# A change to a kernel

A Trainium2 kernel in raw Bass. Each change is traced through the code before it is run; then its result is given, and at the end why.

## The inputs

From the reference program:

~~~python
D_MODEL = 1024
BATCH = 1
SEQ = 256
DEPTH = 2
MIX = D_MODEL
A_WIDTH = MIX // 2
M_WIDTH = MIX - A_WIDTH
A_HEADS = 4
A_DH = A_WIDTH // (2 * A_HEADS)
A_DV = 2 * A_DH
M_HEADS = 4
M_DH = M_WIDTH // M_HEADS
CONV_K = 4
CHUNK = 64
Q_BLOCK = 128
N_BUCKETS = 32
MAX_DIST = 128
D_FF = (7 * D_MODEL) // 2
N_EXPERTS = 8
TOP_K = 2
EPS = 1e-6
IN_SIZES = (A_WIDTH, A_WIDTH, A_WIDTH, M_WIDTH, M_WIDTH, M_WIDTH, M_WIDTH, M_HEADS, M_HEADS)
IN_W = sum(IN_SIZES)
IN_SPLITS = tuple(int(s) for s in np.cumsum(IN_SIZES)[:-1])
kernel_name = "hymba_diffattn_mlstm_moe_trunk"
F32 = jnp.float32
_drawn_inputs = setup_inputs
def setup_inputs(seed: int = 0) -> dict:
    key = jax.random.key(seed)
    ks = jax.random.split(key, 24)
    n_dense = (DEPTH + 1) // 2
    n_moe = DEPTH // 2
    D = D_MODEL
    nrm = jax.random.normal
    gate_b = jnp.stack([
        0.1 * nrm(ks[8], (DEPTH, M_HEADS), F32),
        jnp.linspace(3.0, 6.0, M_HEADS, dtype=F32)[None, :] + 0.1 * nrm(ks[9], (DEPTH, M_HEADS), F32),
    ], axis=1)
    return {
        "x": nrm(ks[0], (BATCH, SEQ, D), F32),
        "c": nrm(ks[1], (BATCH, D), F32),
        "rel_bias": 0.5 * nrm(ks[2], (N_BUCKETS, A_HEADS), F32),
        "ada_w": 0.5 * D ** -0.5 * nrm(ks[3], (DEPTH, D, 6 * D), F32),
        "ada_b": 0.02 * nrm(ks[4], (DEPTH, 6 * D), F32),
        "norm_g": 1.0 + 0.05 * nrm(ks[5], (DEPTH, 4, D), F32),
        "w_in": D ** -0.5 * nrm(ks[6], (DEPTH, D, IN_W), F32),
        "gate_b": gate_b,
        "conv_w": CONV_K ** -0.5 * nrm(ks[10], (DEPTH, CONV_K, 2 * M_WIDTH), F32),
        "conv_b": 0.02 * nrm(ks[11], (DEPTH, 2 * M_WIDTH), F32),
        "lam_vec": 0.1 * nrm(ks[12], (DEPTH, 4, A_DH), F32),
        "attn_norm_g": 1.0 + 0.05 * nrm(ks[13], (DEPTH, A_DV), F32),
        "mlstm_norm_g": 1.0 + 0.05 * nrm(ks[14], (DEPTH, M_WIDTH), F32),
        "w_out": MIX ** -0.5 * nrm(ks[15], (DEPTH, MIX, D), F32),
        "ffn_w1": D ** -0.5 * nrm(ks[16], (n_dense, D, D_FF), F32),
        "ffn_w3": D ** -0.5 * nrm(ks[17], (n_dense, D, D_FF), F32),
        "ffn_w2": D_FF ** -0.5 * nrm(ks[18], (n_dense, D_FF, D), F32),
        "router_w": D ** -0.5 * nrm(ks[19], (n_moe, D, N_EXPERTS), F32),
        "moe_w1": D ** -0.5 * nrm(ks[20], (n_moe, N_EXPERTS, D, D_FF), F32),
        "moe_w3": D ** -0.5 * nrm(ks[21], (n_moe, N_EXPERTS, D, D_FF), F32),
        "moe_w2": D_FF ** -0.5 * nrm(ks[22], (n_moe, N_EXPERTS, D_FF, D), F32),
    }
def setup_inputs(seed=0):
    import zlib
    import numpy as np
    out = dict(_drawn_inputs(seed))
    spreads = {}
    factors = {'conv_b': 5.485}
    for name, (base, spread) in spreads.items():
        noise = np.random.default_rng([zlib.crc32(name.encode()), seed]).standard_normal(out[name].shape)
        drawn = base * np.exp(spread * noise) if base else spread * noise
        out[name] = jnp.asarray(drawn.astype(out[name].dtype))
    for name, factor in factors.items():
        out[name] = (out[name] * factor).astype(out[name].dtype)
    return out
~~~

## The kernel

This version passes the check below. Parts that the changes do not touch are left out, as marked.

~~~python
import math
from contextlib import ExitStack
import numpy as np
import concourse.bass as bass
from concourse import mybir
F32 = mybir.dt.float32
F32R = mybir.dt.float32r
I32 = mybir.dt.int32
U32 = mybir.dt.uint32
ACT = mybir.ActivationFunctionType
ALU = mybir.AluOpType
AX = mybir.AxisListType.X
P = 128
S = 256
NT = S // P
D = 1024
KT = D // P
L = 2
H = 4
DH = 64
DFF = 3584
NE = 8
NC = 512
# ... lines 24 to 29 left out
SPLIT = 4
QW = 1024
GROUPS = [("gate", 0), ("up", 0)]
for _c in range(1, NCH):
    GROUPS += [("gate", _c), ("up", _c), ("down", _c - 1)]
GROUPS += [("down", NCH - 1)]
PASS_Q = 4 * len(GROUPS)
# ... lines 37 to 51 stand in the diff
    for n in range(4):
        for q in range(4):
            yield ("ada", 0, n), q
    for l in range(L):
# ... lines 56 to 63 left out
        if l == 0:
# ... lines 65 to 71 stand in the diff
PLAN = list(plan())
RAW_AT, SPLIT_AT = {}, {}
# ... lines 74 to 77 left out
RAW_MOE, SPLIT_MOE = len(RAW_AT), len(SPLIT_AT)
# ... lines 79 to 101 left out
def trunk(nc, x, c, rel_bias, ada_w, ada_b, norm_g, w_in, gate_b, conv_w, conv_b, lam_vec, attn_norm_g,
          mlstm_norm_g, w_out, ffn_w1, ffn_w3, ffn_w2, router_w, moe_w1, moe_w3, moe_w2, tables, out):
    with ExitStack() as ctx:
# ... lines 105 to 107 left out
        def sem(name):
            if name not in sems:
                sems[name] = ctx.enter_context(nc.semaphore(name))
            return sems[name]
# ... lines 112 to 119 left out
        xn = sb("xn", [P, NT, D])
        K = sb("K", [P, 1536])
        grow = sb("grow", [P, 3, D])
        biasT = sb("biasT", [P, H, S])
        colT = sb("colT", [P, 3, P])
        cact = sb("cact", [P, KT])
# ... lines 126 to 138 left out
        ident, negm, before, iota, ones = (K[:, i * P:(i + 1) * P] for i in range(5))
# ... lines 140 to 150 left out
        aqT, akT = part(2048, H, S), part(3072, H, S)
        av, mv, so = part(4096, NT, NC), part(5120, NT, NC), part(6144, NT, NC)
# ... lines 153 to 156 left out
        pr = part(8960, 2, 2, 384)
        aT = part(10496, 2, 384)
        grows = area[0:H, 8960:8960 + 8 * S].rearrange("p (a b) -> p a b", a=8)
# ... lines 160 to 166 stand in the diff
        ytmp0 = part(6144, D)
# ... lines 168 to 175 left out
        ye_sb = part(2048, D)
# ... lines 177 to 179 left out
        combT = part(4608, S)
# ... lines 181 to 195 left out
        PS = ctx.enter_context(nc.psum_tensor("PS", [P, 8, 512], F32))
# ... lines 197 to 207 left out
        def hidden_source(w1, w3, w2, n, q):
            what, ch = GROUPS[n]
# ... lines 210 to 216 left out
        moe_extra = [part(at, QW) for at in (4864, 5888, 7680, 8704, 9728, 10752, 11776)]
# ... lines 218 to 223 stand in the diff
                self.chunks_before = chunks_before
            def _v(self, base, per):
                base += per * NE * self.round
# ... lines 227 to 233 left out
            def split(self, q):
                if self.e is None:
                    return SPLIT_AT[("ffn", 0, q // 4), q % 4] + 1
                return self._v(SPLIT_MOE + q + 1, PASS_Q)
            def split_static(self, q):
                return (SPLIT_AT[("ffn", 0, 0), 0] if self.e is None else SPLIT_MOE) + q
            def chunk(self, ch):
                return self._v(self.chunks_before + ch + 1, NCH)
            def expert(self, n=1):
                return self._v(n, 1)
# ... lines 244 to 256 left out
        def _(sync):
# ... lines 258 to 262 left out
            def expert_load(e, q, free):
                w1, w3, w2 = (w[0, bass.ds(e, 1)].rearrange("o a b -> (o a) b") for w in (moe_w1, moe_w3, moe_w2))
                what = GROUPS[q // 4][0]
# ... lines 266 to 276 left out
                            sync.wait_ge(sem("hT_lo_done"), TURNS)
# ... lines 278 to 298 left out
        def _(pool):
# ... lines 300 to 305 left out
            def gate_row_loads(l, sub, g, n):
                at = (2 + 3 * sub) * D
                pool.dma_start(grow[:, g, :], ada_b[l, at:at + D].partition_broadcast(P)
# ... lines 309 to 319 stand in the diff
            gate_row_loads(0, 0, 0, 3)
            pool.wait_ge(sem("bias_rows_copied"), 1)
            pool.dma_start(scratch[:, :, :].rearrange("h p n -> p h n"), brows).then_inc(sem("bias_stored"), 16)
            pool.wait_ge(sem("bias_stored"), 16)
# ... lines 324 to 349 stand in the diff
        def _(act):
# ... lines 351 to 366 left out
            def after(ins):
                done[0] += 1
                ins.then_inc(sem("act_step"), 1)
                act.wait_ge(sem("act_step"), done[0])
            def hi_quarter(src, w, w_free):
                if w_free is not None:
                    act.wait_ge(sem("w_used"), w_free)
                nc.scalar.activation(w_hi[:, w % SPLIT, :], src, ACT.Copy).then_inc(sem("hi_ready"), 1)
            def plan_quarter(p, q):
                w = SPLIT_AT[p, q]
# ... lines 377 to 382 stand in the diff
            def norm_tokens(src, junk, what, n):
                for i in range(NT):
                    if what is not None:
                        act.wait_ge(sem(what[i]), n[i])
# ... lines 387 to 398 left out
                        act.wait_ge(sem("hT_lo_done"), t - 2)
# ... lines 400 to 420 left out
                act.wait_ge(sem("w_used"), SPLIT_AT[("in", l, n), 3] + 1)
# ... lines 422 to 450 left out
            def mixer(l):
                for n in range(len(W_IN)):
                    for q in range(4):
# ... lines 454 to 458 left out
                            log_forget(l)
# ... lines 460 to 466 stand in the diff
                    if h < H:
                        n = H * l + h
                        act.wait_ge(sem("scores_max"), n + 1)
                        if n >= 2:
                            act.wait_ge(sem("probs_turned"), n - 1)
                        for cc in range(2):
                            for i in range(NT):
# ... lines 474 to 480 stand in the diff
                        n = H * l + h - 1
                        act.wait_ge(sem("probs_turned"), n + 1)
                        if n >= 1:
                            act.wait_ge(sem("attn_out"), n)
                        nc.scalar.activation(aT, PS[:, 2:4, 0:384], ACT.Copy).then_inc(sem("aT_ready"), 1)
                    if h >= 2:
                        g = h - 2
                        act.wait_ge(sem("head_mixed"), H * l + g + 1)
# ... lines 489 to 494 left out
                roots[0] += 1
# ... lines 496 to 503 stand in the diff
                norm_tokens(lambda i: xs[:, i, :], lambda i: xn[:, i, :], ("x_added",) * 2, (4 * l + 1, 4 * l + 2))
                split_turned(lambda k: modA[:, 1, k:k + 1], lambda k: modcol[:, 24 + k:25 + k],
                             ("late_cols_taken", 1) if l else ("ada_taken", 10))
            def extras(ps, q):
                for ch in range(NCH):
                    if q == LAST_Q[("gate", ch)] + SPLIT:
                        act.wait_ge(sem("w_used"), ps.split(LAST_Q[("gate", ch)]))
                        for b in range(ps.blocks):
                            ins = nc.scalar.activation(hidden[:, b, :], PS[:, ps.gate_bank(b), :], ACT.Silu)
                        ins.then_inc(sem("silu_done"), 1)
                    if q == turn_after(ch) + SPLIT:
                        act.wait_ge(sem("hidden_turned"), ps.chunk(ch))
                        for b in range(ps.blocks):
# ... lines 517 to 527 stand in the diff
            norm_tokens(lambda i: xs[:, i, :], lambda i: xn[:, i, :], ("x_added",) * 2, (3, 4))
# ... lines 529 to 531 left out
            nc.scalar.activation(tw[:, 2:4], tw[:, 0:2], ACT.Exp).then_inc(sem("top_exp"), 1)
            def modulate(k, n):
# ... lines 534 to 537 left out
                if k == KT - 1:
                    ins.then_inc(sem("xg_ready"), 1)
            def expert_hi(n):
                act.wait_ge(sem("xg_ready"), n)
                nc.scalar.activation(hT_hi[:, :, 0:P], xg.rearrange("p (a b) -> p a b", a=KT), ACT.Copy
                                     ).then_inc(sem("xT_hi_done"), 1)
            def moe_round(r):
                g0 = (NE + 1) * r
                for k in range(KT):
                    modulate(k, g0 + 1)
                expert_hi(g0 + 1)
                with act.Fori(0, NE) as e:
# ... lines 550 to 556 stand in the diff
                            modulate(q - 52, e + g0 + 2)
                        if q == LAST_Q[("up", NCH - 1)] + SPLIT:
                            act.wait_ge(sem("w_used"), ps.split(LAST_Q[("up", NCH - 1)]))
# ... lines 560 to 568 stand in the diff
            with act.If(over > 0):
# ... lines 570 to 572 left out
        def _(dve):
            done = [0]
            def after(ins):
                done[0] += 1
                ins.then_inc(sem("dve_step"), 1)
                dve.wait_ge(sem("dve_step"), done[0])
            def lo_quarter(src, w, hi):
                dve.wait_ge(sem("hi_ready"), hi)
                nc.vector.tensor_tensor(w_lo[:, w % SPLIT, :], src, w_hi[:, w % SPLIT, :],
                                        ALU.subtract).then_inc(sem("raw_used"), 1)
# ... lines 583 to 588 stand in the diff
                after(nc.vector.reciprocal(dst, src))
            def normalise():
                for i in range(NT):
                    invert_root(small[:, 4 + i:5 + i], small[:, 2 + i:3 + i])
                    nc.vector.tensor_scalar(xn[:, i, :], xs[:, i, :], small[:, 4 + i:5 + i], None,
                                            ALU.mult).then_inc(sem("xn_ready"), 1)
            turns = [0]
            def split_turned():
                for b in range(4):
                    turns[0] += 1
                    dve.wait_ge(sem("hT_hi_done"), turns[0])
                    nc.vector.tensor_tensor(hT_lo[:, 2 * b:2 * b + 2, :], htmp[:, b % 2, :].rearrange("p (k n) -> p k n", k=2),
                                            hT_hi[:, 2 * b:2 * b + 2, :], ALU.subtract).then_inc(sem("hT_lo_done"), 1)
# ... lines 602 to 611 stand in the diff
                v = raw_slot(r, False)
# ... lines 613 to 622 left out
            def gate_row(l, n, bank, g, gain):
                sub, half = (0 if n // 2 == 2 else 1), slice((n % 2) * NC, (n % 2 + 1) * NC)
                dve.wait_ge(sem(f"grow_loaded{2 * l + sub}"), 32)
                after(nc.vector.tensor_tensor(grow[:, g, half], PS[:, bank, :], grow[:, g, half], ALU.add))
                return nc.vector.tensor_tensor(grow[:, g, half], grow[:, g, half], ngb[:, gain, half], ALU.mult)
# ... lines 628 to 631 left out
            def mod_scale(l, sub):
                at, s = 8 * (4 * l + 2 * sub), 8 * (1 + 3 * sub)
# ... lines 634 to 642 stand in the diff
                                                  colT[:, 1, c], ALU.add)
                    if n in (3, 6):
                        after(ins)
                        ins = mod_scale(0, 0 if n == 3 else 1)
                ins.then_inc(sem("ada_taken"), 1)
            def late_row(m, l, n, bank, g, gain):
                dve.wait_ge(sem("late_rows_summed"), m)
                gate_row(l, n, bank, g, gain).then_inc(sem("late_rows_taken"), 1)
                dve.wait_ge(sem("late_rows_taken"), m)
            def conv(l, half, tap):
                if tap == 0:
                    dve.wait_ge(sem("w_used"), SPLIT_AT[("in", l, half), 3] + 1)
# ... lines 655 to 711 left out
            def mlstm_out(l):
# ... lines 713 to 719 left out
                for i in range(NT):
                    nc.vector.tensor_tensor(heads(xn[:, i, NC:D]), heads(PS[:, 6 + i, :]), wide(dn[:, 4 * i:4 * i + 4]),
                                            ALU.mult).then_inc(sem("num_taken"), 1)
                    dve.wait_ge(sem("num_taken"), NT * l + i + 1)
# ... lines 724 to 731 left out
                    after(ins)
# ... lines 733 to 740 stand in the diff
                n = H * l + h
                r = att[:, h, 4:8]
                dve.wait_ge(sem("exp_done"), n + 1)
                after(nc.vector.reciprocal(r, r))
                after(nc.vector.tensor_scalar(r[:, 2:4], r[:, 2:4], lamc[:, l:l + 1], None, ALU.mult))
# ... lines 746 to 755 stand in the diff
                split_gates(l, l)
                for n in range(len(W_IN)):
                    for q in range(4):
# ... lines 759 to 761 left out
                        if q == 0 and n == 2:
# ... lines 763 to 770 stand in the diff
                            dve.wait_ge(sem("gate_cols"), l + 1)
                            nc.vector.tensor_copy(acol[:], PS[:, 7, 0:16].rearrange("p (a b) -> p a b", a=NT)
                                                  ).then_inc(sem("gate_cols_copied"), 1)
# ... lines 774 to 780 stand in the diff
# ... lines 781 to 792 left out
                for i in range(NT):
                    nc.vector.tensor_tensor(heads(xn[:, i, 0:NC]), heads(xn[:, i, 0:NC]),
                                            wide(small[:, 24 + 4 * i:28 + 4 * i]), ALU.mult)
                    nc.vector.tensor_tensor(heads(xn[:, i, NC:D]), heads(xn[:, i, NC:D]),
# ... lines 797 to 806 stand in the diff
                split_turned()
            def extras(ps, q):
                for ch in range(NCH):
                    if q == LAST_Q[("up", ch)] + SPLIT:
                        dve.wait_ge(sem("w_used"), ps.split(LAST_Q[("up", ch)]))
                        dve.wait_ge(sem("silu_done"), ps.chunk(ch))
# ... lines 813 to 815 left out
                    if q == turn_after(ch) + SPLIT:
                        dve.wait_ge(sem("sT_hi_done"), ps.chunk(ch))
# ... lines 818 to 828 left out
            def lambda_sums():
# ... lines 830 to 832 left out
                nc.vector.tensor_reduce(small[:, 8:12], lamp, AX, ALU.add).then_inc(sem("lam_sums"), 1)
            nc.vector.memset(eps[:], EPS).then_inc(sem("eps_ready"), 1)
            dve.wait_ge(sem("cact_ready"), 1)
            for n in range(4):
# ... lines 837 to 843 left out
# ... lines 844 to 849 stand in the diff
# ... lines 850 to 856 left out
# ... lines 857 to 867 stand in the diff
# ... lines 868 to 871 left out
            late_row(3, 1, 4, 3, 0, 1)
            post(0, 1, lambda i: PS[:, 4 + 2 * i:6 + 2 * i, :], 1)
# ... lines 874 to 881 stand in the diff
            nc.vector.tensor_copy(lgT, PS[0:NE, 6, 0:S]).then_inc(sem("logit_rows"), 1)
# ... lines 883 to 918 left out
            def add_scattered(n, m):
# ... lines 920 to 922 left out
                nc.vector.tensor_tensor(y_sb[:, 1, :].rearrange("p (a b) -> p a b", a=2), PS[:, 2:4, :],
                                        y_sb[:, 1, :].rearrange("p (a b) -> p a b", a=2), ALU.add).then_inc(sem("y_added"), 1)
                dve.wait_ge(sem("y_added"), m)
            def moe_round(r):
                g0 = (NE + 1) * r
# ... lines 928 to 942 stand in the diff
# ... lines 943 to 955 left out
        def _(pe):
# ... lines 957 to 960 left out
            def mm(dst, a, b, start=True, stop=True):
                return nc.tensor.matmul(dst, a, b, start=start, stop=stop, skip_group_check=True)
# ... lines 963 to 970 left out
                    pe.wait_ge(sem("hT_lo_done"), turned[0])
                if turned[0] == 8:
                    pe.wait_ge(sem("ada_taken"), 10)
# ... lines 974 to 983 left out
            def split_ready(q=3):
                pe.wait_ge(sem("hT_lo_done"), turned[0] - 3 + max(q, 1))
            def ada_reduce(n):
                if n in POOL_ADA:
                    m = POOL_ADA.index(n)
                    pe.wait_ge(sem("pool_added"), (KT - 1) * (m + 1))
# ... lines 990 to 1000 stand in the diff
                for j in range(4):
                    ins = mm(PS[:, bank, 4 * n + j:4 * n + j + 1], acc[:, j * P:(j + 1) * P], ones[:, 0:1])
                return ins
            def late_rows(first, rows):
                for m, (l, n, bank) in enumerate(rows):
                    mm(PS[:, bank, :], ones, acc1[:, LATE_ADA.index((l, n)), :]).then_inc(sem("late_rows_summed"), 1)
# ... lines 1007 to 1039 left out
            def mlstm_logits(l, h):
                n = H * l + h
                if h >= 1:
                    pe.wait_ge(sem("sw_done"), n)
# ... lines 1044 to 1050 stand in the diff
                hs = headsel[:, h * P:(h + 1) * P]
                mm(PS[:, 4, 0:S], hs, nm, True, False)
                mm(PS[:, 4, 0:P], ident, negm, False, True)
                mm(PS[:, 4, S:384], hs, nm[:, P:S], False, False)
                mm(PS[:, 4, S:384], ident, negm, False, True).then_inc(sem("decay_logits"), 1)
                mm(PS[:, 5, 0:S], qk[:, H + h, 0:P], qk[:, h, :])
                mm(PS[:, 5, S:384], qk[:, H + h, P:S], qk[:, h, P:S]).then_inc(sem("mqk_done"), 1)
            def mlstm_sums(l, h):
# ... lines 1059 to 1062 left out
                vh = lambda i: mv[:, i, h * P:(h + 1) * P]
                for i in range(NT):
                    for dst, rhs in ((PS[:, 6 + i, h * P:(h + 1) * P], vh),
                                     (PS[:, 5, 384 + 4 * i + h:385 + 4 * i + h], lambda _: ones[:, 0:1])):
                        if i == 0:
                            ins = mm(dst, Sw[:, 0:P], rhs(0))
                        else:
# ... lines 1070 to 1075 stand in the diff
                    b = 2 * (n % 2)
                    for q in range(4):
# ... lines 1078 to 1089 left out
                            ins = token_quarter(w, q, (b, b + 1))
# ... lines 1091 to 1098 stand in the diff
                            mm(PS[:, 7, 8 * i:8 * i + 4], grows[:, 4, i * P:(i + 1) * P], ident[0:H, 0:H])
# ... lines 1100 to 1140 stand in the diff
                        w = SPLIT_AT[("out", l, n), q]
                        pe.wait_ge(sem("raw_used"), RAW_AT[("out", l, n), q] + 1)
                        if n == 0:
# ... lines 1144 to 1150 stand in the diff
                what, ch = GROUPS[q // 4]
                qq = q % 4
                w = ps.split_static(q)
# ... lines 1154 to 1159 stand in the diff
                    pe.wait_ge(sem("sT_lo_done"), ps.chunk(ch))
                if what == "down":
# ... lines 1162 to 1174 left out
                ins.then_inc(sem("w_used"), 1)
# ... lines 1176 to 1198 left out
            for q in range(PASS_Q):
                hidden_quarter(dense, q)
# ... lines 1201 to 1206 stand in the diff
            late_rows(2, ((1, 4, 3),))
# ... lines 1208 to 1229 left out
            def scatter():
                for i in range(NT):
                    for n in range(2):
                        ins = mm(PS[:, (6 if i == 0 else 2) + n, :], combT[:, i * P:(i + 1) * P], ye_sb[:, n * NC:(n + 1) * NC])
                ins.then_inc(sem("scattered"), 1)
            def moe_round(r):
                g0 = (NE + 1) * r
                if r:
# ... lines 1238 to 1251 stand in the diff
                                ins = nc.tensor.transpose(PS[:, 6, i * P:(i + 1) * P], comb[:, i, :], ident)
                            ins.then_inc(sem("comb_turned"), 1)
                        if q == 48:
# ... lines 1255 to 1264 stand in the diff
            with pe.If(over > 0):
# ... lines 1266 to 1282 left out
~~~

## The check

Each version is built for the chip and then run in the instruction-level simulator with its race detector on. The run must end, and the outputs must be finite and agree with the reference within bounds. A version can fail by a data race, a semaphore race, a deadlock, NaN or inf, wrong values, a read of memory that it has not written, or a refusal by the build. The simulator fills memory that was never written with NaN and refuses most reads of bytes that still belong to an earlier tile. The race detector takes semaphore waits and drains, with what follows from them, as order. Queue order serves between TensorE's matmuls and transposes, except in the row-tile case below; on another engine it does not order a compute instruction's write after an earlier compute instruction's read, whatever the distance. It also counts as data races, when nothing orders them, two engines on one PSUM bank and 32-partition quadrant, reads included; two matmuls from different row tiles of one tiling mode into one bank and quadrant; and two Pool instructions in which different Q7 cores both read or both write the same 16 partitions, the cores being counted from each operand's start partition. A wait on an engine's compute instruction covers its earlier compute instructions. Most reads of SBUF or PSUM bytes last written under another tensor's name are refused, padding included.

## Change 1, to the kernel above

~~~diff
--- before.py
+++ after.py
@@ -37,15 +37,19 @@
 LAST_Q = {g: 4 * i + 3 for i, g in enumerate(GROUPS)}
 assert PASS_Q % MOE_RAW == 0 and PASS_Q % SPLIT == 0
 def turn_after(c):
-    return LAST_Q[("up", 0)] if c == 0 else LAST_Q[("down", c - 1)]
+    return LAST_Q[("gate", 1)] if c == 0 else LAST_Q[("down", c - 1)]
 W_IN = [("mq", 1536), ("mk", 2048), ("mv", 2560), ("mo", 3072), ("aq", 0), ("ak", 512), ("av", 1024)]
 GATE_COL = 3584
 FEATURE_MAJOR = ("mq", "mk", "aq", "ak")
+AHEAD = SPLIT - 1
 DECAY_AT = (1, 3, 5, 7)
-ADA_BESIDE = {0: 4, 1: 5, 5: 6}
+ADA_BESIDE = {1: 4, 4: 5, 5: 6}
 POOL_ADA = (7, 8, 9)
-ADA_ORDER = [0, 1, 2, 3, 4, 5, 7, 8, 9, 6]
+ADA_ORDER = [0, 1, 2, 3, 4, 7, 8, 9, 6, 5]
+ADA_EARLY = 5
 LATE_ADA = [(0, 10), (0, 11)] + [(1, n) for n in range(12)]
+LATE_POOL = LATE_ADA[8:]
+LATE_AFTER = (0, 2, 5, 7, 10, 12, 15, 17)
 TURNS = 4 * 6
 def plan():
     late = iter(LATE_ADA)
@@ -65,7 +69,7 @@
             for i in range(len(GROUPS)):
                 for q in range(4):
                     yield ("ffn", 0, i), q
-                if i % 3 != 2:
+                if i in LATE_AFTER:
                     p = ("ada", *next(late))
                     for q in range(4):
                         yield p, q
@@ -160,7 +164,7 @@
         hidden = part(7168, NT, NC)
         htmp = part(5120, 2, NC)
         acc0 = part(4096, 2, NC)
-        acc6 = grow[:, 1, 0:NC]
+        acc56 = grow[:, 1, :].rearrange("p (a b) -> p a b", a=2)
         accp = [grow[:, 2, 0:NC], grow[:, 2, NC:D], part(7936, NC)]
         acc1 = part(0, len(LATE_ADA), NC)
         pool_w = part(11264, 2, NC)
@@ -218,6 +222,8 @@
         def moe_slot(q):
             s = q % MOE_RAW
             return raw[:, s, :] if s < RAW else moe_extra[s - RAW]
+        def score_bank(h):
+            return 6 * (h % 2)
         class Pass:
             def __init__(self, blocks, chunks_before, e=None, round_=0):
                 self.blocks, self.e, self.round = blocks, e, round_
@@ -309,11 +315,27 @@
                                ).then_inc(sem(f"grow_loaded{2 * l + sub}"), 16)
                 pool.dma_start(ngb[:, n, :], norm_g[l, 1 + 2 * sub, :].partition_broadcast(P)
                                ).then_inc(sem(f"grow_loaded{2 * l + sub}"), 16)
+            pieces = [(0, n, accp[m]) for m, n in enumerate(POOL_ADA)]
+            pieces += [(l, n, acc1[:, LATE_ADA.index((l, n)), :]) for l, n in LATE_POOL]
             def ada_row(i):
-                n, k = POOL_ADA[i // KT], i % KT
-                pool.dma_start(pool_w[:, i % 2, :], ada_w[0, k * P:(k + 1) * P, n * NC:(n + 1) * NC]
+                (l, n, _), k = pieces[i // KT], i % KT
+                pool.dma_start(pool_w[:, i % 2, :], ada_w[l, k * P:(k + 1) * P, n * NC:(n + 1) * NC]
                                ).then_inc(sem(f"pool_loaded{i % 2}"), 16)
-            rows = len(POOL_ADA) * KT
+            def ada_sums(first, last):
+                for i in range(first * KT, last * KT):
+                    m, k = i // KT, i % KT
+                    row, acc = pool_w[:, i % 2, :], pieces[m][2]
+                    pool.wait_ge(sem(f"pool_loaded{i % 2}"), 16 * (i // 2 + 1))
+                    if k == 0:
+                        nc.gpsimd.tensor_scalar(acc, row, cact[:, k:k + 1], None, ALU.mult).then_inc(sem("pool_scaled"), 1)
+                        pool.wait_ge(sem("pool_scaled"), i + 1)
+                    else:
+                        nc.gpsimd.tensor_scalar(row, row, cact[:, k:k + 1], None, ALU.mult).then_inc(sem("pool_scaled"), 1)
+                        pool.wait_ge(sem("pool_scaled"), i + 1)
+                        nc.gpsimd.tensor_tensor(acc, acc, row, ALU.add).then_inc(sem("pool_added"), 1)
+                        pool.wait_ge(sem("pool_added"), i - m)
+                    if i + 2 < KT * len(pieces):
+                        ada_row(i + 2)
             pool.wait_ge(sem("cact_ready"), 1)
             for i in range(2):
                 ada_row(i)
@@ -324,26 +346,15 @@
             for h in range(H):
                 skew = bass.AP(scratch, h * P * 384 + P - 1, [[383, P], [1, S]])
                 pool.dma_start(biasT[:, h, :], skew).then_inc(sem("bias_loaded"), 16)
-            for i in range(rows):
-                m, k = i // KT, i % KT
-                row, acc = pool_w[:, i % 2, :], accp[m]
-                pool.wait_ge(sem(f"pool_loaded{i % 2}"), 16 * (i // 2 + 1))
-                if k == 0:
-                    nc.gpsimd.tensor_scalar(acc, row, cact[:, k:k + 1], None, ALU.mult).then_inc(sem("pool_scaled"), 1)
-                    pool.wait_ge(sem("pool_scaled"), i + 1)
-                else:
-                    nc.gpsimd.tensor_scalar(row, row, cact[:, k:k + 1], None, ALU.mult).then_inc(sem("pool_scaled"), 1)
-                    pool.wait_ge(sem("pool_scaled"), i + 1)
-                    nc.gpsimd.tensor_tensor(acc, acc, row, ALU.add).then_inc(sem("pool_added"), 1)
-                    pool.wait_ge(sem("pool_added"), i - m)
-                if i + 2 < rows:
-                    ada_row(i + 2)
+            ada_sums(0, len(POOL_ADA))
             pool.wait_ge(sem("gw_split"), 1)
             gw_load(pool, 1)
             pool.wait_ge(sem("x_added"), 2)
             gate_row_loads(0, 1, 1, 0)
             gate_row_loads(1, 0, 0, 1)
-            gate_row_loads(1, 1, 2, 2)
+            gate_row_loads(1, 1, 2, 3)
+            pool.wait_ge(sem("hT_lo_done"), 12)
+            ada_sums(len(POOL_ADA), len(pieces))
             pool.wait_ge(sem("gw_split"), 2)
             gw_load(pool, 2)
         @block.scalar
@@ -377,6 +388,9 @@
                 r = RAW_AT[p, q]
                 act.wait_ge(sem(f"raw_loaded{r % RAW}"), 16 * (r // RAW + 1))
                 hi_quarter(raw[:, r % RAW, :], w, w - SPLIT + 1 if w >= SPLIT else None)
+            def ahead(p):
+                for q in range(AHEAD):
+                    plan_quarter(p, q)
             def root(dst, src, n, scale):
                 nc.scalar.activation(dst, src, ACT.Sqrt, bias=eps[:, 0:1], scale=scale).then_inc(sem("root_done"), 1)
             roots = [0]
@@ -460,7 +474,9 @@
                         for h in range(H):
                             if 4 * (n - 4) + q == DECAY_AT[h] + 3:
                                 decay(l, h)
-                        plan_quarter(("in", l, n), q)
+                        if n or q >= AHEAD:
+                            plan_quarter(("in", l, n), q)
+                ahead(("out", l, 0))
                 evacuate(l, len(W_IN) - 1)
                 nc.scalar.activation(acol[:, :, 4:8], acol[:, :, 4:8], ACT.Exp, scale=-1.0).then_inc(sem("floor_ready"), 1)
                 for h in range(H + 2):
@@ -474,7 +490,7 @@
                                 o, w = (0, P) if i == 0 else (P, S)
                                 at = 2 * cc + i
                                 ins = nc.scalar.activation(
-                                    pr[:, h % 2, cc, o:o + w], PS[:, cc, o:o + w], ACT.Exp,
+                                    pr[:, h % 2, cc, o:o + w], PS[:, score_bank(h) + cc, o:o + w], ACT.Exp,
                                     bias=att[:, h, at:at + 1], accum_out=att[:, h, 4 + at:5 + at])
                         ins.then_inc(sem("exp_done"), 1)
                     if 1 <= h <= H:
@@ -496,8 +512,10 @@
                 root(mroot, msq, roots[0], 1.0 / P)
                 split_turned(lambda k: mixA[:, k:k + 1], lambda k: 0.0)
                 for n in range(2):
-                    for q in range(4):
+                    for q in range(0 if n else AHEAD, 4):
                         plan_quarter(("out", l, n), q)
+                if l == 0:
+                    ahead(("ffn", 0, 0))
                 act.wait_ge(sem("w_used"), SPLIT_AT[("out", l, 1), 3] + 1)
                 norm_tokens(lambda i: PS[:, 4 + 2 * i:6 + 2 * i, :], lambda i: xn[:, i, :].rearrange("p (a b) -> p a b", a=2),
                             None, None)
@@ -517,11 +535,14 @@
                             ins = nc.scalar.activation(sT_hi[:, :, b * P:(b + 1) * P],
                                                        PS[:, ps.up_bank(b), :].rearrange("p (a b) -> p a b", a=4), ACT.Copy)
                         ins.then_inc(sem("sT_hi_done"), 1)
+            ahead(("in", 0, 0))
             split_turned(lambda k: modA[:, 0, k:k + 1], lambda k: modcol[:, k:k + 1], ("ada_taken", 4))
             mixer(0)
             for q in range(PASS_Q):
                 extras(dense, q)
-                plan_quarter(("ffn", 0, q // 4), q % 4)
+                if q >= AHEAD:
+                    plan_quarter(("ffn", 0, q // 4), q % 4)
+            ahead(("in", 1, 0))
             act.wait_ge(sem("w_used"), dense.split(PASS_Q - 1))
             norm_tokens(lambda i: PS[:, 4 + 2 * i:6 + 2 * i, :], lambda i: xn[:, i, :].rearrange("p (a b) -> p a b", a=2),
                         None, None)
@@ -550,7 +571,11 @@
                     ps = moe_pass(e, r)
                     for q in range(PASS_Q):
                         extras(ps, q)
-                        if q == 20:
+                        if q == 4:
+                            act.wait_ge(sem("w_used"), ps.split(0))
+                            nc.scalar.activation(ye_sb.rearrange("p (a b) -> p a b", a=2), PS[:, 4:6, :], ACT.Copy
+                                                 ).then_inc(sem("ye_ready"), 1)
+                        if q == 28:
                             act.wait_ge(sem("comb_turned"), ps.expert())
                             nc.scalar.activation(combT, PS[:, 6, 0:S], ACT.Copy).then_inc(sem("combT_ready"), 1)
                         if 52 <= q < 52 + KT:
@@ -560,9 +585,9 @@
                             expert_hi(e + g0 + 2)
                         act.wait_ge(sem(f"moe_loaded{q % MOE_RAW}"), ps.moe_loaded(q))
                         hi_quarter(moe_slot(q), ps.split_static(q), ps.split(q) - SPLIT)
-                    act.wait_ge(sem("w_used"), ps.split(PASS_Q - 1))
-                    nc.scalar.activation(ye_sb.rearrange("p (a b) -> p a b", a=2), PS[:, 4:6, :], ACT.Copy
-                                         ).then_inc(sem("ye_ready"), 1)
+                act.wait_ge(sem("w_used"), SPLIT_MOE + (r + 1) * NE * PASS_Q)
+                nc.scalar.activation(ye_sb.rearrange("p (a b) -> p a b", a=2), PS[:, 4:6, :], ACT.Copy
+                                     ).then_inc(sem("ye_ready"), 1)
             moe_round(0)
             act.wait_ge(sem("flag_ready"), 1)
             over = act.value_load(flag[0:1, 0:1], min_val=0, max_val=1)
@@ -583,6 +608,9 @@
             def plan_quarter(p, q):
                 lo_quarter(raw[:, RAW_AT[p, q] % RAW, :], SPLIT_AT[p, q], SPLIT_AT[p, q] + 1)
             roots = [0]
+            def ahead(p):
+                for q in range(AHEAD):
+                    plan_quarter(p, q)
             def invert_root(dst, src):
                 roots[0] += 1
                 dve.wait_ge(sem("root_done"), roots[0])
@@ -602,10 +630,10 @@
             def ada_acc(l, n):
                 if (l, n) in LATE_ADA:
                     return acc1[:, LATE_ADA.index((l, n)), :]
-                return acc0[:, n % 2, :] if n < 6 else acc6
+                return acc0[:, n % 2, :] if n < 5 else acc56[:, n - 5, :]
             def ada_sum(l, n, q):
                 acc = ada_acc(l, n)
-                if l == 0 and q == 0 and 2 <= n < 6:
+                if l == 0 and q == 0 and 2 <= n < 5:
                     dve.wait_ge(sem("ada_summed"), n - 1)
                 r = RAW_AT[("ada", l, n), q]
                 dve.wait_ge(sem(f"raw_loaded{r % RAW}"), 16 * (r // RAW + 1))
@@ -634,9 +662,10 @@
                 return nc.vector.scalar_tensor_tensor(modA[:, sub, :], modcol[:, s:s + 8], 1.0, colT[:, 0, at:at + 8],
                                                       ALU.add, ALU.mult)
             def ada_take(n):
-                dve.wait_ge(sem("ada_summed"), ADA_ORDER.index(n) + 1)
+                i = ADA_ORDER.index(n)
+                dve.wait_ge(sem("ada_summed"), i + 1 if i < ADA_EARLY else len(ADA_ORDER))
                 if n // 2 == 2:
-                    ins = gate_row(0, n, 5, 0, 3)
+                    ins = gate_row(0, n, 5 if n == 4 else 1, 0, 3)
                 else:
                     c = slice(4 * n, 4 * n + 4)
                     ins = nc.vector.tensor_tensor(modcol[:, c], PS[:, 0 if n >= 6 else 4, c],
@@ -733,8 +762,8 @@
             def scores_max(l, h):
                 dve.wait_ge(sem("scores_done"), H * l + h + 1)
                 mx = att[:, h, 0:4].rearrange("p (c i) -> p c i", c=2)
-                nc.vector.tensor_reduce(mx[:, :, 0], PS[:, 0:2, 0:P], AX, ALU.max)
-                after(nc.vector.tensor_reduce(mx[:, :, 1], PS[:, 0:2, P:384], AX, ALU.max))
+                nc.vector.tensor_reduce(mx[:, :, 0], PS[:, score_bank(h):score_bank(h) + 2, 0:P], AX, ALU.max)
+                after(nc.vector.tensor_reduce(mx[:, :, 1], PS[:, score_bank(h):score_bank(h) + 2, P:384], AX, ALU.max))
                 nc.vector.tensor_scalar(att[:, h, 0:4], att[:, h, 0:4], -1.0, None, ALU.mult
                                         ).then_inc(sem("scores_max"), 1)
             def combine(l, h):
@@ -746,10 +775,10 @@
                 dve.wait_ge(sem("attn_out"), n + 1)
                 o = slice(h * P, (h + 1) * P)
                 for i in range(NT):
-                    ins = nc.vector.tensor_scalar(xn[:, i, o], PS[:, 4 + h, S + i * P:S + (i + 1) * P], r[:, 2 + i:3 + i], None, ALU.mult)
+                    ins = nc.vector.tensor_scalar(xn[:, i, o], PS[:, 4 + h % 2, S + i * P:S + (i + 1) * P], r[:, 2 + i:3 + i], None, ALU.mult)
                 after(ins)
                 for i in range(NT):
-                    ins = nc.vector.scalar_tensor_tensor(xn[:, i, o], PS[:, 4 + h, i * P:(i + 1) * P], r[:, i:i + 1], xn[:, i, o],
+                    ins = nc.vector.scalar_tensor_tensor(xn[:, i, o], PS[:, 4 + h % 2, i * P:(i + 1) * P], r[:, i:i + 1], xn[:, i, o],
                                                          ALU.mult, ALU.subtract)
                 ins.then_inc(sem("head_mixed"), 1)
             def mixer(l):
@@ -763,8 +792,8 @@
                             gate_rows_in(l)
                         if q == 3 and n == 3:
                             gate_chain(l)
-                        if l == 0 and n == 3 and q in (1, 2):
-                            ada_take(3 + q)
+                        if l == 0 and n == 3 and q == 3:
+                            ada_take(4)
                         if l == 0 and n in ADA_BESIDE:
                             ada_sum(0, ADA_BESIDE[n], q)
                         if q == 2 and n == 4:
@@ -774,7 +803,9 @@
                         for h in range(H):
                             if 4 * (n - 4) + q == DECAY_AT[h] + 3:
                                 mlstm_weights(l, h)
-                        plan_quarter(("in", l, n), q)
+                        if n or q >= AHEAD:
+                            plan_quarter(("in", l, n), q)
+                ahead(("out", l, 0))
                 nc.vector.tensor_scalar(mixA[:, 0:H], colT[:, 2, l:l + 1].to_broadcast([P, H]),
                                         float(1.0 - (0.8 - 0.6 * math.exp(-0.3 * l))), None, ALU.mult)
                 after(nc.vector.tensor_copy(mixA[:, H:2 * H], colT[:, 2, 2 + 4 * l:6 + 4 * l]))
@@ -797,10 +828,11 @@
                                             wide(mroot[:, 4 * i:4 * i + 4]), ALU.mult).then_inc(sem("mixed_ready"), 1)
                 split_turned()
                 for n in range(2):
-                    for q in range(4):
+                    for q in range(0 if n else AHEAD, 4):
                         plan_quarter(("out", l, n), q)
                 if l == 0:
-                    for m in (7, 8, 9, 6):
+                    ahead(("ffn", 0, 0))
+                    for m in ADA_ORDER[ADA_EARLY:]:
                         ada_take(m)
                 post(l, 0, lambda i: PS[:, 4 + 2 * i:6 + 2 * i, :], 2 * l)
                 normalise()
@@ -844,6 +876,7 @@
                 else:
                     ada_take(n - 1)
             ada_take(3)
+            ahead(("in", 0, 0))
             split_turned()
             dve.wait_ge(sem("lam_exp"), 1)
             for l in range(L):
@@ -857,11 +890,13 @@
             for g in range(len(GROUPS)):
                 for q in range(4):
                     extras(dense, 4 * g + q)
-                    plan_quarter(("ffn", 0, g), q)
-                if g % 3 != 2:
+                    if g or q >= AHEAD:
+                        plan_quarter(("ffn", 0, g), q)
+                if g in LATE_AFTER:
                     for q in range(4):
                         ada_sum(*LATE_ADA[nxt], q)
                     nxt += 1
+            ahead(("in", 1, 0))
             late_row(1, 0, 10, 1, 1, 0)
             late_row(2, 0, 11, 2, 1, 0)
             dve.wait_ge(sem("late_cols_summed"), 1)
@@ -874,8 +909,8 @@
             normalise()
             split_turned()
             late_row(4, 1, 5, 4, 0, 1)
-            late_row(5, 1, 10, 5, 2, 2)
-            late_row(6, 1, 11, 7, 2, 2)
+            late_row(5, 1, 10, 5, 2, 3)
+            late_row(6, 1, 11, 7, 2, 3)
             mixer(1)
             split_gates(2, None)
             dve.wait_ge(sem("gates_done"), 3)
@@ -928,15 +963,14 @@
                 if r:
                     nc.vector.tensor_scalar(ranks, ranks, -float(P), None, ALU.add).then_inc(sem("ranks_moved"), 1)
                     dve.wait_ge(sem("ranks_moved"), 1)
-                nc.vector.memset(combT, 0.0)
-                nc.vector.memset(ye_sb, 0.0).then_inc(sem("zeros_ready"), 1)
+                nc.vector.memset(combT, 0.0).then_inc(sem("zeros_ready"), 1)
                 onehots(disp, sel, slice(0, 1)).then_inc(sem("disp_ready"), 1)
                 expert_lo(g0 + 1)
                 with dve.Fori(0, NE) as e:
                     ps = moe_pass(e, r)
                     for q in range(PASS_Q):
                         extras(ps, q)
-                        if q == 2:
+                        if q == 10:
                             add_scattered(e + g0 + 1, e + g0 + 1)
                         if q == 4:
                             onehots(comb, gates, bass.ds(e, 1)).then_inc(sem("comb_ready"), 1)
@@ -990,11 +1024,11 @@
                     acc = accp[m]
                 else:
                     pe.wait_ge(sem("raw_used"), RAW_AT[("ada", 0, n), 3] + 1)
-                    acc = acc0[:, n % 2, :] if n < 6 else acc6
+                    acc = acc0[:, n % 2, :] if n < 5 else acc56[:, n - 5, :]
                 if n:
-                    pe.wait_ge(sem("ada_taken"), ADA_ORDER.index(n))
+                    pe.wait_ge(sem("ada_taken"), min(ADA_ORDER.index(n), ADA_EARLY))
                 if n // 2 == 2:
-                    mm(PS[:, 5, :], ones, acc).then_inc(sem("ada_summed"), 1)
+                    mm(PS[:, 5 if n == 4 else 1, :], ones, acc).then_inc(sem("ada_summed"), 1)
                 else:
                     columns(acc, n, 0 if n >= 6 else 4).then_inc(sem("ada_summed"), 1)
             def columns(acc, n, bank):
@@ -1044,7 +1078,7 @@
                 else:
                     pe.wait_ge(sem("qk_ready"), 2 * (l + 1))
                     if l == 0:
-                        pe.wait_ge(sem("ada_taken"), 6)
+                        pe.wait_ge(sem("ada_taken"), ADA_EARLY)
                     else:
                         pe.wait_ge(sem("late_rows_taken"), 6)
                 nm = grows[:, 0, :]
@@ -1070,6 +1104,38 @@
                             mm(dst, Sw[:, P:S], rhs(0), True, False)
                             ins = mm(dst, Sw[:, S:384], rhs(1), False, True)
                 ins.then_inc(sem("mlstm_sums"), 1)
+            def scores(l, h):
+                if h >= 2:
+                    pe.wait_ge(sem("exp_done"), H * l + h - 1)
+                elif h == 1:
+                    pe.wait_ge(sem("num_taken"), NT * (l + 1))
+                elif l == 0:
+                    pe.wait_ge(sem("bias_loaded"), 16 * H)
+                for cc in range(2):
+                    a, b = slice(cc * DH, (cc + 1) * DH), score_bank(h) + cc
+                    mm(PS[:, b, 0:P], ident, biasT[:, h, P:S], True, False)
+                    mm(PS[:, b, P:384], ident, biasT[:, h, :], False, False)
+                    mm(PS[:, b, 0:P], aqT[a, h, 0:P], akT[a, h, 0:P], False, True)
+                    ins = mm(PS[:, b, P:384], aqT[a, h, P:S], akT[a, h, :], False, True)
+                ins.then_inc(sem("scores_done"), 1)
+            def turn_probs(l, h):
+                pe.wait_ge(sem("exp_done"), H * l + h + 1)
+                for cc in range(2):
+                    for j in range(3):
+                        ins = nc.tensor.transpose(PS[:, 2 + cc, j * P:(j + 1) * P],
+                                                  pr[:, h % 2, cc, j * P:(j + 1) * P], ident)
+                ins.then_inc(sem("probs_turned"), 1)
+            def attn_sums(l, h):
+                pe.wait_ge(sem("aT_ready"), H * l + h + 1)
+                if h >= 2:
+                    pe.wait_ge(sem("head_mixed"), H * l + h - 1)
+                vh = lambda i: av[:, i, h * P:(h + 1) * P]
+                for cc in range(2):
+                    o = PS[:, 4 + h % 2, 2 * cc * P:2 * (cc + 1) * P]
+                    mm(o[:, 0:P], aT[:, cc, 0:P], vh(0))
+                    mm(o[:, P:S], aT[:, cc, P:S], vh(0), True, False)
+                    ins = mm(o[:, P:S], aT[:, cc, S:384], vh(1), False, True)
+                ins.then_inc(sem("attn_out"), 1)
             def mixer(l):
                 for n, (name, _) in enumerate(W_IN):
                     piece_free(l, n)
@@ -1091,8 +1157,8 @@
                         ins.then_inc(sem("w_used"), 1)
                     if n == 0:
                         small_rows(l, [PS[0:H, 7, 0:S], PS[0:H, 7, S:2 * S]])
-                    if l == 0 and n in (1, 2):
-                        ada_reduce(3 + n)
+                    if l == 0 and n == 2:
+                        ada_reduce(4)
                     if n == 3:
                         pe.wait_ge(sem("gate_ready"), l + 1)
                         for i in range(NT):
@@ -1100,41 +1166,13 @@
                             ins = mm(PS[:, 7, 8 * i + 4:8 * i + 8], grows[:, 6, i * P:(i + 1) * P], ident[0:H, 0:H])
                         ins.then_inc(sem("gate_cols"), 1)
                 pe.wait_ge(sem("in_out"), 5 * (l + 1))
-                for h in range(H + 1):
-                    if h < H:
-                        n = H * l + h
-                        if h >= 1:
-                            pe.wait_ge(sem("exp_done"), n)
-                        if n == 0:
-                            pe.wait_ge(sem("bias_loaded"), 16 * H)
-                        for cc in range(2):
-                            a = slice(cc * DH, (cc + 1) * DH)
-                            mm(PS[:, cc, 0:P], ident, biasT[:, h, P:S], True, False)
-                            mm(PS[:, cc, P:384], ident, biasT[:, h, :], False, False)
-                            mm(PS[:, cc, 0:P], aqT[a, h, 0:P], akT[a, h, 0:P], False, True)
-                            ins = mm(PS[:, cc, P:384], aqT[a, h, P:S], akT[a, h, :], False, True)
-                        ins.then_inc(sem("scores_done"), 1)
-                    if h >= 1:
-                        g = h - 1
-                        n = H * l + g
-                        pe.wait_ge(sem("exp_done"), n + 1)
-                        if g >= 1:
-                            pe.wait_ge(sem("aT_ready"), n)
-                        for cc in range(2):
-                            for j in range(3):
-                                ins = nc.tensor.transpose(PS[:, 2 + cc, j * P:(j + 1) * P],
-                                                          pr[:, g % 2, cc, j * P:(j + 1) * P], ident)
-                        ins.then_inc(sem("probs_turned"), 1)
-                        pe.wait_ge(sem("aT_ready"), n + 1)
-                        if g == 0:
-                            pe.wait_ge(sem("num_taken"), NT * (l + 1))
-                        vh = lambda i: av[:, i, g * P:(g + 1) * P]
-                        for cc in range(2):
-                            o = PS[:, 4 + g, 2 * cc * P:2 * (cc + 1) * P]
-                            mm(o[:, 0:P], aT[:, cc, 0:P], vh(0))
-                            mm(o[:, P:S], aT[:, cc, P:S], vh(0), True, False)
-                            ins = mm(o[:, P:S], aT[:, cc, S:384], vh(1), False, True)
-                        ins.then_inc(sem("attn_out"), 1)
+                scores(l, 0)
+                scores(l, 1)
+                for h in range(H):
+                    turn_probs(l, h)
+                    if h + 2 < H:
+                        scores(l, h + 2)
+                    attn_sums(l, h)
                 turn("mixed_ready", (NT * l + 1, NT * l + 2))
                 for n in range(2):
                     for q in range(4):
@@ -1144,7 +1182,7 @@
                             split_ready(q)
                         token_quarter(w, q, (4 + n, 6 + n)).then_inc(sem("w_used"), 1)
                     if l == 0 and n == 0:
-                        for m in (7, 8, 9, 6):
+                        for m in ADA_ORDER[ADA_EARLY:]:
                             ada_reduce(m)
                 turn("xn_ready", (4 * l + 3, 4 * l + 4))
             def hidden_quarter(ps, q):
@@ -1154,6 +1192,8 @@
                 pe.wait_ge(sem("raw_used"), ps.raw(q))
                 if ps.e is None and q < 4:
                     split_ready(q)
+                if qq == 0 and what == "gate" and ch == 1:
+                    pe.wait_ge(sem("silu_done"), ps.chunk(0))
                 if qq == 0 and what == "up" and ch > 0:
                     pe.wait_ge(sem("sT_lo_done"), ps.chunk(ch - 1))
                 if qq == 0 and what == "down" and ch == NCH - 1:
@@ -1201,6 +1241,7 @@
             pe.wait_ge(sem("raw_used"), RAW_AT[("in", 1, 0), 0])
             pe.wait_ge(sem("sT_lo_done"), NCH)
             late_rows(0, ((0, 10, 1), (0, 11, 2)))
+            pe.wait_ge(sem("pool_added"), (KT - 1) * (len(POOL_ADA) + len(LATE_POOL)))
             for n in (0, 1, 2, 3, 6, 7, 8, 9):
                 ins = columns(acc1[:, LATE_ADA.index((1, n)), :], n, 0)
             ins.then_inc(sem("late_cols_summed"), 1)
@@ -1238,14 +1279,19 @@
                     pe.wait_ge(sem("y_added"), g0)
                 pe.wait_ge(sem("disp_ready"), g0 + 1)
                 gather()
-                pe.wait_ge(sem("xg_ready"), g0 + 1)
                 pe.wait_ge(sem("zeros_ready"), r + 1)
-                scatter()
+                for n in range(2):
+                    for j in range(2):
+                        mm(PS[:, 4 + n, j * S:(j + 1) * S], combT[:, 0:P], combT)
                 with pe.Fori(0, NE) as e:
                     ps = moe_pass(e, r)
                     pe.wait_ge(sem("xT_ready"), e + g0 + 1)
+                    pe.wait_ge(sem("combT_ready"), ps.expert(0))
                     for q in range(PASS_Q):
-                        if q == 12:
+                        if q == 5:
+                            pe.wait_ge(sem("ye_ready"), e + g0 + 1)
+                            scatter()
+                        if q == 20:
                             pe.wait_ge(sem("comb_ready"), ps.expert())
                             pe.wait_ge(sem("y_added"), e + g0 + 1)
                             for i in range(NT):
@@ -1255,10 +1301,8 @@
                             pe.wait_ge(sem("disp_ready"), e + g0 + 2)
                             gather()
                         hidden_quarter(ps, q)
-                    pe.wait_ge(sem("ye_ready"), ps.expert())
-                    pe.wait_ge(sem("combT_ready"), ps.expert())
-                    pe.wait_ge(sem("xg_ready"), e + g0 + 2)
-                    scatter()
+                pe.wait_ge(sem("ye_ready"), g0 + NE + 1)
+                scatter()
             moe_round(0)
             pe.wait_ge(sem("flag_ready"), 1)
             over = pe.value_load(flag[0:1, 0:1], min_val=0, max_val=1)
~~~

### Trace

1. Hunks in order.
- Constants: `turn_after(0)` 7→11, `ADA_BESIDE`, `ADA_ORDER`, `ADA_EARLY`, `LATE_POOL`, `LATE_AFTER`, `AHEAD = 3`.
- `plan()`: late pieces at eight groups.
- `acc56` takes `grow[:, 1, :]`; new `score_bank`.
- Pool: `ada_sums` over nine pieces, `ngb` row 3 for the last gate row, wait on `hT_lo_done` 12.
- ACT and DVE: `ahead`, score banks, `ye_sb` copy moved, `combT` copy at q 28.
- DVE: `ada_take` waits, attention banks `4 + h % 2`, `ye_sb` memset removed, add at q 10.
- PE: ada waits and bank 1, `scores`/`turn_probs`/`attn_sums`, `silu_done` wait, `pool_added` wait, zero matmuls into banks 4 and 5, scatter at q 5, transposes at q 20.

2. Late plan. NCH is 7, so there are 21 groups. `LATE_AFTER` has 8 entries and covers `LATE_ADA[0:8]`; Pool takes the other 6. DVE's loop uses the same `g in LATE_AFTER`, so `raw_used` still counts in plan order.

3. Chunk 0 turning. Gate 1 is q 8..11. Does it overwrite the gate bank before Silu reads it? ACT does Silu in `extras` at q 7, and PE now waits `silu_done` at q 8. DVE multiplies at q 11. The turn belongs after q 11; the PE line that places it is left out. ACT copies `sT_hi` at q 15, before its own quarter 15, having needed only `w_used` through q 10. PE at q 12 (up 1) waits `sT_lo_done`, which needs nothing from q 12. ACT's Silu for chunk 1 is also at q 15 and writes `hidden`; the loop reaches ch 0 first and waits `hidden_turned`, so the old `hidden` has been read.

4. Splitting ahead. For `ahead(("ffn", 0, 0))`, ACT needs `w_used` for out n=1 quarters 0..2. PE reaches them after `ada_reduce` of (7, 8, 9, 6, 5), each needing only `ada_taken` ≥ 5, `raw_used` and `pool_added`. None needs DVE's later takes, so no cycle. For `ahead(("in", 1, 0))` the last needs the third-last dense quarter. For `ahead(("out", l, 0))` PE must finish piece 6 quarters 0..2, and only piece 6 is evacuated afterwards.

5. Early ada pieces. n=4 sums into `acc0[:, 0]` after `ada_summed` ≥ 3, when n=2 has been read. PE reduces it after input piece 2 into bank 5; DVE takes it at piece 3 q 3, giving `ada_taken` 5, which the first `mlstm_logits` waits for. The others go to bank 0 columns and bank 1. Could DVE read bank 0 while PE writes other columns? Each take waits `ada_summed` ≥ 10, so PE has finished. The next turn has `turned[0] == 8` and waits `ada_taken` 10 = 4 + 1 + 5. Bank 1 was free, because out n=0 q 3 had waited for every `hT_lo_done` of the turn.

6. `acc56` uses `grow[:, 1]`, reloaded by Pool only after `x_added` 2, which follows the takes in DVE order. `ngb[:, 3]` is last read by `gate_row(0, 5, ...)`, also earlier. `late_row(5)` and `(6)` use gain 3, matching the load.

7. Pool sums. At i = 71, m = 8: `pool_added` ≥ 63, and PE waits 7·9 = 63. At i = 24, k = 0 and `pool_scaled` ≥ 25. Row i+2 is loaded into slot i%2 only after the last read of that slot. Rows 24 and 25 sit in `pool_w` (11264..12287) through the rest of mixer 0; printed neighbours `aT` (10496..11263) and `pr` end below it. Pool writes `acc1` rows 8..13, columns 4096..7167, which overlap `av`, `htmp` and `ytmp0`. `hT_lo_done` 12 = three turns, so DVE has made its last `htmp` read and is past post(0, 0). The next `htmp` use follows the late columns, which wait 63. All Pool operands start on partition 0, so each core keeps its own partitions, and waits separate the instructions.

8. Attention. `scores(0)` uses banks 0,1; `scores(1)` banks 6,7 after `num_taken` 2(l+1), so the numerators have been read. `scores(2)` waits `exp_done` for head 0; `scores(3)` for head 1. `turn_probs(1)` rewrites banks 2,3; its old `aT_ready` wait is gone, but `attn_sums(0)` already waited `aT_ready` ≥ 1. `attn_sums(2)` rewrites bank 4 after `head_mixed` 1. `aT` itself is guarded by ACT's `attn_out` wait. Out-projection banks 4..7 follow `mixed_ready`.

9. Could `num_taken` before `scores(1)` make a cycle? DVE's `scores_max(1)` waits `scores_done` 2. That closes a cycle only if `mlstm_out` stands after `scores_max(1)`; lines 781 to 792 are left out. If it stands before head 0, or between heads 0 and 1, the order holds. The printed lines do not show a cycle.

10. MoE start. `combT` is zeroed by DVE; four matmuls write zeros to all 512 columns of banks 4 and 5. ACT at e=0, q 4 copies them over all 1024 columns of `ye_sb`, so it is written before scatter although its memset is gone. PE waited `disp_ready` and `zeros_ready`, ordering earlier DVE uses.

11. MoE loop. PE q 0 → `w_used` → ACT q 4 → `ye_ready` e+g0+1 → PE q 5 scatter → DVE q 10 add → PE q 20 transposes → ACT q 28 copy. No link points backwards. `ye_ready`: 8 in the loop plus 1 after = 9 = g0+NE+1 for round 0. Down 0 begins at q 16, after the q 5 wait, so banks 4,5 are not overwritten during ACT's copy. `ye_sb` is rewritten only after next q 0, past its scatter.

12. Removed waits. `xg_ready` before scatter: `xT_ready` at loop start follows it, and for the final scatter the last `ye_ready` follows ACT's modulates. `combT_ready` before the final scatter is covered likewise: ACT's `combT` copy precedes that `ye_ready`, and a wait on an engine's compute instruction covers its earlier compute instructions.

13. Scatter at q 5 writes banks 6,7,2,3 while up 0 accumulates from q 4. Is `up_bank(0)` 2? The definition is left out. Gather and comb transposes already ran mid-pass, and choosing 2,3 beside 6,7 fits gate and up on banks 0,1, though this stays unproved.

14. Forecast: counts, zero regions and buffer reuse close on the printed lines. The riskiest new access is scatter at q 5, with `ye_ready` ordering its operand and `xT_ready` its banks; the `num_taken` position is next. Neither yields a fault from printed code, so a pass is expected.

Verdict before the run: it passes the check (chance of passing: 77 in 100).

### Result

The version passed the check.

## Why change 1 passed

A near version deadlocked:

~~~text
DeadlockException: Deadlock detected!
simulate(): machine quiescent with 30 timeline(s) still parked — deadlock:
  core 0 I-195: parked on SemWait { wait: SyncWait { sync_type: semaphore, id: 114, ant_name: Some("raw_used"), wait_mode: sem_ge_imm, wait_value: Some(65), wait_reg: None }, receive_overhead_ns: 0 }
  core 0 I-2131: parked on SemWait { wait: SyncWait { sync_type: semaphore, id: 154, ant_name: Some("x_added"), wait_mode: sem_ge_imm, wait_value: Some(2), wait_reg: None }, receive_overhead_ns: 8 }
[cut]
~~~

From that version to this one:

~~~diff
--- before.py
+++ after.py
@@ -47,4 +47,5 @@
 POOL_ADA = (7, 8, 9)
 ADA_ORDER = [0, 1, 2, 3, 4, 7, 8, 9, 6, 5]
+ADA_EARLY = 5
 LATE_ADA = [(0, 10), (0, 11)] + [(1, n) for n in range(12)]
 LATE_POOL = LATE_ADA[8:]
@@ -662,5 +663,6 @@
                                                       ALU.add, ALU.mult)
             def ada_take(n):
-                dve.wait_ge(sem("ada_summed"), ADA_ORDER.index(n) + 1)
+                i = ADA_ORDER.index(n)
+                dve.wait_ge(sem("ada_summed"), i + 1 if i < ADA_EARLY else len(ADA_ORDER))
                 if n // 2 == 2:
                     ins = gate_row(0, n, 5 if n == 4 else 1, 0, 3)
@@ -831,5 +833,5 @@
                 if l == 0:
                     ahead(("ffn", 0, 0))
-                    for m in (7, 8, 9, 6, 5):
+                    for m in ADA_ORDER[ADA_EARLY:]:
                         ada_take(m)
                 post(l, 0, lambda i: PS[:, 4 + 2 * i:6 + 2 * i, :], 2 * l)
@@ -1025,5 +1027,5 @@
                     acc = acc0[:, n % 2, :] if n < 5 else acc56[:, n - 5, :]
                 if n:
-                    pe.wait_ge(sem("ada_taken"), ADA_ORDER.index(n))
+                    pe.wait_ge(sem("ada_taken"), min(ADA_ORDER.index(n), ADA_EARLY))
                 if n // 2 == 2:
                     mm(PS[:, 5 if n == 4 else 1, :], ones, acc).then_inc(sem("ada_summed"), 1)
@@ -1077,5 +1079,5 @@
                     pe.wait_ge(sem("qk_ready"), 2 * (l + 1))
                     if l == 0:
-                        pe.wait_ge(sem("ada_taken"), 5)
+                        pe.wait_ge(sem("ada_taken"), ADA_EARLY)
                     else:
                         pe.wait_ge(sem("late_rows_taken"), 6)
@@ -1181,5 +1183,5 @@
                         token_quarter(w, q, (4 + n, 6 + n)).then_inc(sem("w_used"), 1)
                     if l == 0 and n == 0:
-                        for m in (7, 8, 9, 6, 5):
+                        for m in ADA_ORDER[ADA_EARLY:]:
                             ada_reduce(m)
                 turn("xn_ready", (4 * l + 3, 4 * l + 4))
~~~

The easiest place to break was the end of layer 0's mixer. DVE runs `ahead(("ffn", 0, 0))` before its takes of 7, 8, 9, 6, 5. That split needs `hi_ready`, and ACT's `w - SPLIT + 1` makes the first ffn quarter wait until PE has used quarter 0 of out n=1. PE reaches that quarter only after the five reduces.

In the near version `ada_reduce(8)` waited for `ada_taken` ≥ 6, so DVE had to take 7 first, which stood behind the split: PE → DVE → ACT → PE. The message shows a wait for `raw_used` 65 and one for `x_added` 2. The latter matches Pool's `pool.wait_ge(sem("x_added"), 2)`; both are likely waits downstream of that cycle, which the printed part does not name.

`min(ADA_ORDER.index(n), ADA_EARLY)` holds all five reduces at 5, which the take of n=4 supplies. This removes the alternation that kept PE's writes and DVE's reads of bank 0 apart. `len(ADA_ORDER)` in `ada_take` restores it: DVE reads after `ada_summed` reaches 10. The rule against two engines on one bank and quadrant is in the check and on the Trainium skill's PSUM page; the cycle follows from the code. The pass does not settle chip behaviour.

The trace in hindsight. The forecast was right. Step 4 decided it by following the split through the five reduces, and step 5 closed bank 0 with `ada_summed` ≥ 10. One statement in step 4 is false: "the last needs the third-last dense quarter". The third quarter ahead shares its `w_hi` slot with the quarter four places earlier, the second-last dense one; this still makes no cycle. Step 9's place of `mlstm_out`, step 13's guess for `up_bank(0)` and step 3's place of the turn rested on left-out lines. The pass settles these for the simulator: no deadlock or bank conflict was reported. It does not print those lines.

To carry over. When one engine's work is moved ahead of its semaphore increments, follow each other engine's next wait round to that work. When a wait is loosened to break such a cycle, check which later wait still keeps two engines off the same PSUM bank and quadrant.
